# A change to a kernel

A Trainium2 kernel in raw Bass. Each change is traced through the code before it is run; then its result is given, and at the end why.

## The inputs

From the reference program:

~~~python
D_MODEL = 1024
BATCH = 1
SEQ = 512
DEPTH = 2
D_FF = 2816
N_MOD = 9
SSD_INNER = 1024
SSD_HEADDIM = 64
SSD_HEADS = SSD_INNER // SSD_HEADDIM
SSD_GROUPS = 2
SSD_STATE = 128
SSD_CONV = 5
SSD_CHUNK = 128
CONV_CH = SSD_INNER + 2 * SSD_GROUPS * SSD_STATE
MLA_HEADS = 8
QK_NOPE = 128
QK_ROPE = 64
V_DIM = 128
Q_LORA = 512
KV_LORA = 256
ATTN_WIDTH = MLA_HEADS * V_DIM
Q_BLOCK = 128
ROPE_THETA = 10000.0
IN_SPLITS = (SSD_INNER, CONV_CH, 2 * SSD_HEADS, Q_LORA, KV_LORA + QK_ROPE)
IN_COLS = sum(IN_SPLITS)
MIX_WIDTH = SSD_INNER + ATTN_WIDTH
EPS = 1e-6
kernel_name = 'hybrid_ssd_mla_macaron_encoder'
~~~

The reference program's inputs, by name, type and shape:

~~~text
x: float32 [1, 512, 1024]
c: float32 [1, 1024]
positions: int32 [1, 512]
ada_w: float32 [2, 1024, 9216]
ada_b: float32 [2, 9216]
norm_g: float32 [2, 3, 1024]
ffn_w_gate: float32 [2, 2, 1024, 2816]
ffn_w_up: float32 [2, 2, 1024, 2816]
ffn_w_down: float32 [2, 2, 2816, 1024]
w_in: float32 [2, 1024, 3424]
conv_w: float32 [2, 5, 1536]
conv_b: float32 [2, 1536]
dt_bias: float32 [2, 2, 16]
a_log: float32 [2, 2, 16]
d_skip: float32 [2, 16]
ssd_norm_g: float32 [2, 1024]
q_norm_g: float32 [2, 512]
w_q_b: float32 [2, 512, 1536]
kv_norm_g: float32 [2, 256]
w_kv_b: float32 [2, 256, 2048]
attn_norm_g: float32 [2, 1024]
w_out: float32 [2, 2048, 1024]
final_norm_g: float32 [1024]
~~~

## The kernel

This version passes the check below. Parts that the changes do not touch are left out, as marked.

~~~python
from contextlib import ExitStack
import numpy as np
import concourse.bass as bass
from concourse import mybir
F32 = mybir.dt.float32
F32R = mybir.dt.float32r
I32 = mybir.dt.int32
ACT = mybir.ActivationFunctionType
ALU = mybir.AluOpType
AXX = mybir.AxisListType.X
P = 128
DEPTH = 2
SEQ = 512
DM = 1024
DFF = 2816
KC = DM // P
FC = DFF // P
TC = SEQ // P
HEADS = 16
HD = 64
GRP = 2
# ... lines 22 to 24 left out
MH = 8
NOPE, ROPE, VD = 128, 64, 128
QL, KVL = 512, 256
QC, KVC = QL // P, KVL // P
# ... lines 29 to 32 left out
ITEM = 8 * P
UP_ITEMS = 2 * FC
DN_PER = 3
DN_ITEMS = KC * DN_PER
MX_ITEMS = 1 + CCH + 8 + QC + KVC + 1 + KC + 2 * 5 + KC
# ... lines 38 to 41 left out
I_DT, I_CONV, I_Z = 0, 1, 1 + CCH
I_QA = I_Z + 8
I_KV = I_QA + QC
I_KR = I_KV + KVC
I_OS = I_KR + 1
I_MLA = I_OS + KC
I_OA = I_MLA + 10
# ... lines 49 to 51 left out
P_SG = P_NG + 3 * KC
P_QG = P_SG + KC
P_KG = P_QG + QC
# ... lines 55 to 57 left out
P_AL = P_DB + 2 * HEADS
P_DS = P_AL + 2 * HEADS
# ... lines 60 to 66 stand in the diff
C3 = float(TWO_PI - C1 - C2)
# ... lines 68 to 70 left out
    def __init__(self, sem, per, first=0):
        self.sem, self.per, self.first = sem, per, first
    def at(self, layer, n):
        return layer * self.per + (self.first + n)
class Chain:
    def __init__(self, eng, sig, layer):
        self.eng, self.sig, self.layer, self.n = eng, sig, layer, 0
# ... lines 78 to 81 left out
def build_trunk(nc, xT, cT, pos, invf, consts, params, finalg, w_up, w_dn, w_mx, w_ada, out):
    ctx = ExitStack()
    base = -(-nc.sbuf_base // 32) * 32
    top = [base]
    def at(name, shape, dt, off):
        return nc.alloc_sbuf_tensor_at(name, shape, dt, offset=off)
# ... lines 88 to 96 left out
    hH = sb("h_hi", [P, KC, SEQ], F32R)
    hL = sb("h_lo", [P, KC, SEQ], F32R)
    raw = [sb(f"w_raw{j}", [P, ITEM]) for j in range(2)]
    wH = [sb(f"w_hi{j}", [P, ITEM], F32R) for j in range(2)]
    wL = [sb(f"w_lo{j}", [P, ITEM], F32R) for j in range(2)]
    cst = sb("consts_sb", [P, 5, P])
    triU, triL, ones, ident, perm = (cst[:, i, :] for i in range(5))
    cosT = sb("cosT", [P, SEQ])
    sinT = sb("sinT", [P, SEQ])
    par = sb("par", [P, NPAR])
    fing = sb("fing", [P, KC])
    mod = sb("mod", [P, 3, 3, KC])
# ... lines 109 to 114 stand in the diff
    ada_in = sb("ada_in", [P, 3, DM])
    acc = sb("ada_acc", [P, 3, DM])
    R0 = top[0]
    K = 1024
# ... lines 119 to 122 left out
    sqs = at("sq_sum", [P, SEQ], F32, R0 + 90 * K)
    prod = [ms, rstd]
    sq = at("scaled", [P, KC, SEQ], F32, R0)
    rawq = at("q_kv_raw", [P, 7, SEQ], F32, R0)
    zs = at("silu_z", [P, TC, DM], F32, R0 + 14 * K)
    xtok = at("x_tok", [P, TC, DM], F32, R0 + 30 * K)
    dec = at("decay", [P, 2, HEADS, P], F32, R0 + 46 * K)
    cbuf = at("conv_acc", [P, 2, SEQ], F32, R0 + 46 * K)
    xs = at("x_feat", [P, 2, SEQ], F32, R0 + 50 * K)
    xdt = at("x_dt", [P, 2, DM], F32, R0 + 62 * K)
    xw = at("x_w", [P, DM], F32, R0 + 70 * K)
# ... lines 134 to 140 stand in the diff
    cs3 = at("cs3", [P, 3, P], F32, R0 + 92 * K)
    assert R0 + 94 * K + 512 <= nc.sbuf_usable_end, (R0 + 94 * K + 512, nc.sbuf_usable_end)
    sbk = at("state_b", [P, 3, DM], F32, A0)
# ... lines 144 to 149 stand in the diff
    ofm = at("att_out", [P, MH, SEQ], F32, R0)
    qaH = at("qa_hi", [P, QC, SEQ], F32R, R0 + 16 * K)
    qaL = at("qa_lo", [P, QC, SEQ], F32R, R0 + 24 * K)
    ckH = at("ckv_hi", [P, KVC, SEQ], F32R, R0 + 32 * K)
    ckL = at("ckv_lo", [P, KVC, SEQ], F32R, R0 + 36 * K)
    krH = at("kr_hi", [P, SEQ], F32R, R0 + 40 * K)
    krL = at("kr_lo", [P, SEQ], F32R, R0 + 42 * K)
# ... lines 157 to 160 left out
    qnH = at("qn_hi", [P, 4, SEQ], F32R, R0 + 60 * K)
# ... lines 162 to 168 stand in the diff
    pr = at("probs", [P, 3, SEQ], F32, A0 + 16 * K)
    ms2, rstd2 = pr[:, 0, :], pr[:, 1, :]
    rt = [ms, rstd]
    sm = at("softmax_small", [P, 3, 4], F32, R0 + 92 * K)
    posi = at("pos_i", [P, SEQ], I32, R0)
# ... lines 174 to 179 stand in the diff
        return Signal(ctx.enter_context(nc.semaphore(name)), per, first)
    go = sem("go")
    passed = {e: sem(f"passed_{e}") for e in ("gp", "dve", "pe")}
    w_land = [sem(f"w_land{j}", 16 * NI // 2) for j in range(2)]
# ... lines 184 to 195 stand in the diff
    p_step = sem("prologue_step")
    trig_done = sem("trig_done")
    x_new = sem("x_new", 4 * KC, 2)
    sq_mul = sem("sq_mul", 3 * KC)
    sq_add = sem("sq_added", 3 * KC, KC + 1)
# ... lines 201 to 205 left out
    h_lo = sem("h_lo_done", 3 * KC)
# ... lines 207 to 209 left out
    ff_lo = sem("ff_lo_done", 2 * FC, 2)
# ... lines 211 to 214 left out
    trx = sem("x_transposed", len(TR))
# ... lines 216 to 221 stand in the diff
    cs_mm = sem("cs_mm", 1)
# ... lines 223 to 225 left out
    u_w = sem("xw_done", 6)
    st_mm = sem("state_mm", 6)
    st_up = sem("state_done", 6)
    cb_mm = sem("cb_mm", 1)
    cb_ok = sem("cb_masked_done", 1)
    r_land = [sem(f"rows_land{d}", 16 * TC) for d in range(2)]
    d_dif = sem("dif_done", 2 * TC)
    d_ex = sem("decay_exp", 2 * TC)
    m_ok = sem("m_done", 2 * TC)
    skip_x = sem("skip_x_done", TC)
    x_dt = sem("x_dt_done", 2 * TC)
    yd_mm = sem("ydiag_mm", TC)
    y_raw = sem("y_gated", TC)
    y_sq = sem("y_sq", 2 * TC)
    y_ms = sem("y_ms", TC)
    y_rs = sem("y_rs", TC)
# ... lines 242 to 245 left out
    y_lo = sem("y_lo_done", 2 * TC)
    l_sq = sem("lora_sq_done", 6)
    l_sum = sem("lora_sum", 2)
    l_ms = sem("lora_ms", 2)
    l_rs = sem("lora_rstd", 2)
    l_u = sem("lora_u", 6)
    l_hi = sem("lora_hi", 6)
    l_lo = sem("lora_lo", 6)
    rp_in = sem("rope_in", 5)
    rp_mm = sem("rope_rot", 5)
    rp_out = sem("rope_out", 5)
    rp_hi = sem("rope_hi", 5)
    rp_lo = sem("rope_lo", 5)
# ... lines 259 to 268 left out
    p_tr = sem("probs_T", MH * TC)
    p_hi = sem("pT_hi_done", MH * TC)
    p_lo = sem("pT_lo_done", MH * TC)
# ... lines 272 to 277 stand in the diff
    a_u = sem("att_u", MH)
    a_hi = sem("att_hi", MH)
    a_lo = sem("att_lo", MH)
# ... lines 281 to 288 left out
    def per_head(tile, d, c):
        col = (d * TC + c) * HEADS
        return tile[:, col:col + HEADS].unsqueeze(2).to_broadcast([P, HEADS, HD])
    def heads(t):
        return t.rearrange("p (h n) -> p h n", n=HD)
    @block.sync
# ... lines 295 to 301 stand in the diff
            src = w_ada[bass.ds(group * ADA_Q + (k * 3 + m), 1), :, :]
# ... lines 303 to 311 stand in the diff
                sp.dma_start(fing[:, :], finalg).then_inc(pos_land.sem, 16)
        with sp.Fori(0, DEPTH) as l:
            sp.wait_ge(x_new.sem, x_new.at(l, 0))
# ... lines 315 to 353 left out
        sp.wait_ge(stored.sem, 16)
    @block.gpsimd
    def _(gp):
# ... lines 357 to 362 stand in the diff
                gp.tensor_tensor(wL[slot][:, :], raw[slot][:, :], wH[slot][:, :],
                                 ALU.subtract).then_inc(w_lo.sem, 1)
# ... lines 365 to 368 left out
                gp.sem_inc(passed["gp"].sem, 1)
                gp.memset(acc[:, :, :], 0.0).then_inc(acc_zero.sem, 1)
            def ffn(j, first):
# ... lines 372 to 382 left out
                with gp.Fori(0, DN_ITEMS // 2 - 1) as i:
                    for q in range(2):
                        lo(i * 2 + (first + UP_ITEMS + 2 + q), q)
            ffn(0, 0)
# ... lines 387 to 414 stand in the diff
    @block.scalar
    def _(act):
# ... lines 417 to 422 left out
        with act.Fori(0, DEPTH) as l:
            def wait(sig, n):
                act.wait_ge(sig.sem, sig.at(l, n))
# ... lines 426 to 429 left out
            def root(dst, src, inverse, n, done):
                wait(inverse, n)
                act.activation(dst, src, ACT.Sqrt).then_inc(done.sem, 1)
# ... lines 433 to 458 left out
            def ahead(n):
                while issued[0] <= n:
                    m = FF_ITEMS + issued[0]
                    hi(m, m % 2, m // 2 + 1)
                    issued[0] += 1
            def used(n):
                ahead(n + 1)
# ... lines 466 to 471 stand in the diff
                    if s >= 2:
# ... lines 473 to 500 left out
            def load_rows(c):
                for d in range(2):
                    src = cs_dram[d:d + 1, :, c * P:(c + 1) * P].to_broadcast([P, HEADS, P])
                    act.dma_start(dec[:, d, :, :], src).then_inc(r_land[d].sem, 16)
            def decay_exp(c):
                for d in range(2):
                    wait(d_dif, 2 * c + d + 1)
                    act.activation(dec[:, d, :, :], dec[:, d, :, :], ACT.Exp).then_inc(d_ex.sem, 1)
            load_rows(0)
            for z in range(2):
                used(I_Z + 4 * z + 1)
                used(I_Z + 4 * z + 3)
# ... lines 513 to 556 stand in the diff
                for h in range(4):
                    act.activation(kH[:, h, :], ps[:, h, :], ACT.Copy).then_inc(k_hi.sem, 1)
                used(i0 + 1)
                for t in range(TC):
# ... lines 561 to 567 stand in the diff
                        act.activation(qnH[:, 2 * p + h, :], ps[:, 3 + 2 * p + h, :],
                                       ACT.Copy).then_inc(qn_hi.sem, 1)
                ahead(i0 + 6)
                for s in range(SOFT + 3):
# ... lines 572 to 583 left out
                    if 2 <= s < SOFT + 2:
                        m = n - 2
                        t = m % TC
                        wait(p_tr, m + 1)
# ... lines 588 to 597 stand in the diff
                act.activation(hH[:, c, :], ofm[:, c, :], ACT.Copy).then_inc(a_hi.sem, 1)
            ahead(MX_ITEMS - 1)
# ... lines 600 to 603 left out
    def _(dve):
# ... lines 605 to 608 left out
        def pro(ins):
# ... lines 610 to 632 stand in the diff
                pro(dve.tensor_scalar(ang[:, :], kk[:, :], invs[:, 0:1], None, ALU.mult))
                pro(dve.tensor_scalar(kk[:, :], ang[:, :], 1.0 / TWO_PI, ROUND, ALU.mult, ALU.add))
# ... lines 635 to 646 left out
        with dve.Fori(0, DEPTH) as l:
            do = Chain(dve, v_step, l)
            def wait(sig, n):
                dve.wait_ge(sig.sem, sig.at(l, n))
# ... lines 651 to 660 left out
            def mean(dst, bank, n, done):
                do(dve.tensor_scalar(dst, ps[:, bank, :], 1.0 / n, EPS, ALU.mult, ALU.add))
                dve.reciprocal(dst, dst).then_inc(done.sem, 1)
# ... lines 664 to 667 left out
                def lo(c):
                    wait(h_hi, n * KC + c + 1)
                    dve.scalar_tensor_tensor(hL[:, c, :], sq[:, c, :], mod[:, n, 0, c:c + 1],
                                             hH[:, c, :], ALU.add, ALU.subtract
                                             ).then_inc(h_lo.sem, 1)
# ... lines 673 to 682 left out
            def square(d, n, new):
                src = x[:, bass.ds(d, 1), :].rearrange("p a n -> p (a n)")
                wait(x_new, new)
                wait(sq_add, d + n * KC)
                dve.tensor_tensor(ms[:, :], src, src, ALU.mult).then_inc(sq_mul.sem, 1)
                wait(sq_mul, d + (n * KC + 1))
                dve.tensor_tensor(sqs[:, :], sqs[:, :], ms[:, :], ALU.add).then_inc(sq_add.sem, 1)
# ... lines 690 to 742 left out
            def halves(t):
# ... lines 744 to 752 stand in the diff
                dve.scalar_tensor_tensor(sab, sxr, -1.0, sxr, ALU.mult, ALU.max).then_inc(d_abs.sem, 1)
            def softplus_end():
# ... lines 755 to 765 left out
                for d in range(2):
                    ea = sea[:, d * HEADS:(d + 1) * HEADS].unsqueeze(1).to_broadcast([P, TC, HEADS])
                    last = dve.scalar_tensor_tensor(adv[:, d, :, :], dtv[:, d, :, :], -1.0, ea,
# ... lines 769 to 772 left out
            for s in range(CCH):
                wait(cen, s + 1)
                for k in (0, 1, 3, 4):
                    sh = k - KSZ // 2
                    a, b = max(0, -sh), min(SEQ, SEQ - sh)
                    ins = dve.scalar_tensor_tensor(
# ... lines 779 to 794 left out
            for d in range(2):
                for g in range(GRP):
                    tri = (triL if d else triU).unsqueeze(1).to_broadcast([P, TC, P])
                    ins = dve.tensor_tensor(cbm[:, d, :, g, :],
# ... lines 799 to 806 left out
            def weighted(d, c, n):
                if n:
                    wait(st_mm, n)
                dve.tensor_tensor(heads(xw[:, :]), heads(xtok[:, c, :]), per_head(uu, d, c),
                                  ALU.mult).then_inc(u_w.sem, 1)
            def bank2(b):
                return ps[:, b:b + 2, :].rearrange("p b n -> p (b n)")
            def add_state(dst, src, d, c, n):
                wait(st_mm, n + 1)
                if src is None:
                    dve.tensor_copy(dst, bank2(0)).then_inc(st_up.sem, 1)
                    return
                do(dve.tensor_tensor(heads(dst), heads(src), per_head(cdec, d, c), ALU.mult))
                dve.tensor_tensor(dst, dst, bank2(0), ALU.add).then_inc(st_up.sem, 1)
# ... lines 821 to 823 left out
            def differences(c):
                for d in range(2):
                    wait(r_land[d], 16 * (c + 1))
                    col = (d * TC + c) * HEADS
                    at_s = sxr[:, col:col + HEADS].unsqueeze(2).to_broadcast([P, HEADS, P])
# ... lines 829 to 849 stand in the diff
# ... lines 850 to 859 left out
# ... lines 860 to 871 stand in the diff
                        wait(y_lo, 2 * c + b)
                    gain = par[:, P_SG + 4 * b:P_SG + 4 * b + 4].unsqueeze(2).to_broadcast([P, 4, P])
# ... lines 874 to 877 left out
# ... lines 878 to 910 stand in the diff
                    wait(rp_lo, r)
                do(dve.tensor_tensor(rt[1][:, :], ps[:, 2, :], sinT[:, :], ALU.mult))
                do(dve.tensor_tensor(rt[0][:, :], rt[0][:, :], cosT[:, :], ALU.mult))
                dve.tensor_tensor(rt[0][:, :], rt[0][:, :], rt[1][:, :],
# ... lines 915 to 921 stand in the diff
                    dve.tensor_tensor(kL[:, h, :], ps[:, h, :], kH[:, h, :],
                                      ALU.subtract).then_inc(k_lo.sem, 1)
# ... lines 924 to 958 left out
            wait(a_sum, 1)
            mean(ms[:, :], 6, DM, a_ms)
# ... lines 961 to 967 stand in the diff
        dve.tensor_scalar(ms[:, :], ps[:, 6, :], 1.0 / DM, EPS,
                          ALU.mult, ALU.add).then_inc(p_step.sem, 1)
# ... lines 970 to 976 left out
    def _(pe):
        pe.sem_inc(w_used.sem, 2)
        pe.wait_ge(pos_land.sem, 64)
        def three(dst, aH, aL, bH, bL, first, last):
            pe.matmul(dst, aH, bH, start=first, stop=False)
            pe.matmul(dst, aH, bL, start=False, stop=False)
            return pe.matmul(dst, aL, bH, start=False, stop=last)
        with pe.Fori(0, DEPTH) as l:
            def wait(sig, n):
                pe.wait_ge(sig.sem, sig.at(l, n))
            def mod_vectors(g):
                wait(ada_done, ADA_Q * g)
                for q in range(3 * KC):
                    m, c = divmod(q, KC)
# ... lines 991 to 1002 stand in the diff
                          ).then_inc(n_sum.sem, 1)
            def blocks(dst, slot, n, rhsH, rhsL, k0=0, last=KC, width=P, off=0,
# ... lines 1005 to 1011 stand in the diff
                                k == 0, k == last - 1)
                return end
            def ffn(j, first):
# ... lines 1015 to 1018 left out
                with pe.Fori(0, FC // 2) as i:
                    for s in range(2):
                        for q in range(2):
                            free = sg_done if q == 0 else prod_done
# ... lines 1023 to 1032 stand in the diff
                        s, part = divmod(q, DN_PER)
                        if part == 0:
# ... lines 1035 to 1040 stand in the diff
            f = FF_ITEMS
            def ready(n):
                wait(w_lo, f + n + 1)
# ... lines 1044 to 1057 stand in the diff
                    if s >= 2:
# ... lines 1059 to 1064 stand in the diff
                    wait(csilu, c + 1)
# ... lines 1066 to 1092 left out
            def state(c, n):
                wait(u_w, n + 1)
                for g in range(GRP):
                    last = pe.matmul(ps[:, g, :], btok[:, c, g * NST:(g + 1) * NST],
                                     xw[:, g * SEQ:(g + 1) * SEQ], start=True, stop=True)
                last.then_inc(st_mm.sem, 1)
            wait(cs_cp, 1)
            for z in range(2):
                if z:
                    wait(z_ev, TC)
                for q in range(4):
# ... lines 1104 to 1113 left out
                    if n in (0, 2, 4):
# ... lines 1115 to 1151 stand in the diff
                        last = pe.matmul(ps[:, g, col:col + HD], dec[:, d, h, :],
# ... lines 1153 to 1158 stand in the diff
                for b in range(2):
                    for k in range(4):
                        col = (4 * b + k) * P
# ... lines 1162 to 1185 stand in the diff
                i0 = I_MLA + 5 * hg
# ... lines 1187 to 1190 left out
                for h in range(4):
                    for k in range(KVC):
                        w = slice((k * 4 + h) * P, (k * 4 + h + 1) * P)
                        last = three(ps[:, h, :], wH[slot][:, w], wL[slot][:, w],
                                     ckH[:, k, :], ckL[:, k, :], k == 0, k == KVC - 1)
                last.then_inc(w_used.sem, 1)
                slot = ready(i0 + 1)
                for t in range(TC):
                    tok = slice(t * P, (t + 1) * P)
                    for k in range(KVC):
                        w = slice(k * SEQ, (k + 1) * SEQ)
# ... lines 1202 to 1221 left out
                for s in range(SOFT + 3):
# ... lines 1223 to 1244 left out
                    if 2 <= s < SOFT + 2:
# ... lines 1246 to 1249 left out
                        for k in range(TC):
# ... lines 1251 to 1259 stand in the diff
def chunks(v, n):
# ... lines 1261 to 1299 left out
    for hg in range(2):
# ... lines 1301 to 1320 left out
        first = m % ROPE < ROPE // 2
# ... lines 1322 to 1364 left out
~~~

## The check

Each version is built for the chip and then run in the instruction-level simulator with its race detector on. The run must end, and the outputs must be finite and agree with the reference within bounds. A version can fail by a data race, a semaphore race, a deadlock, NaN or inf, wrong values, a read of memory that it has not written, or a refusal by the build. The simulator fills memory that was never written with NaN and refuses most reads of bytes that still belong to an earlier tile.

## Change 1, to the kernel above

~~~diff
--- before.py
+++ after.py
@@ -60,7 +60,7 @@
 NPAR = P_DS + HEADS
 DVE_STEPS = 179
 ADA_Q = 24
-PRO_ANGLES = KC - 1 + 12
+PRO_ANGLES = 12
 TWO_PI = 2 * np.pi
 C1 = 6.28125
 C2 = float(np.array([np.array([TWO_PI - C1], np.float32).view(np.int32)[0] & -4096], np.int32).view(np.float32)[0])
@@ -109,6 +109,7 @@
     csil = sb("csil", [P, KC])
     cin = sb("cin", [P, KC])
     invs = sb("invs", [P, 1])
+    MS0 = top[0]
     ms = sb("ms", [P, SEQ])
     rstd = sb("rstd", [P, SEQ])
     A0 = top[0]
@@ -134,7 +135,8 @@
     yb = at("y_buf", [P, DM], F32, R0 + 74 * K)
     bfm = at("b_feat", [P, GRP, SEQ], F32, R0 + 74 * K)
     btok = at("b_tok", [P, TC, GRP * NST], F32, R0 + 78 * K)
-    sf = at("state_f", [P, DM], F32, R0 + 82 * K)
+    sf = [at("state_f1", [P, DM], F32, R0 + 82 * K), at("state_f2", [P, DM], F32, MS0),
+          at("state_f3", [P, DM], F32, R0 + 78 * K)]
     yt = at("y_feat", [P, 4, P], F32, R0 + 86 * K)
     small = at("ssd_small", [P, 8, P], F32, R0 + 88 * K)
     dtt, adt, sxr, sab, sp1, sp2, uu, sea = (small[:, i, :] for i in range(8))
@@ -144,6 +146,7 @@
     cbm = at("cb_masked", [P, 2, TC, GRP, P], F32, A0 + 12 * K)
     cfm = at("c_feat", [P, GRP, SEQ], F32, A0 + 20 * K)
     csT = at("cs_rows", [HEADS, 2, SEQ], F32, R0 + 62 * K)
+    dtf = at("dt_feat", [2 * HEADS, SEQ], F32, R0 + 62 * K)
     yt2 = at("y_part", [P, DM], F32, R0 + 94 * K + 512)
     assert R0 + 98 * K + 512 <= nc.sbuf_usable_end, (R0 / K, nc.sbuf_usable_end)
     ssq = at("y_ssq", [P, 8], F32, R0 + 92 * K + 1536)
@@ -162,7 +165,8 @@
     qnL = at("qn_lo", [P, 4, SEQ], F32R, R0 + 68 * K)
     qrH = at("qr_hi", [P, 2, SEQ], F32R, R0 + 76 * K)
     qrL = at("qr_lo", [P, 2, SEQ], F32R, R0 + 80 * K)
-    asq = at("att_sq", [P, MH, SEQ], F32, R0 + 44 * K)
+    asq = at("att_sq", [P, SEQ], F32, R0 + 44 * K)
+    asum = at("att_sq_sum", [P, SEQ], F32, R0 + 46 * K)
     ptH = at("pT_hi", [P, TC, SEQ], F32R, A0)
     ptL = at("pT_lo", [P, TC, SEQ], F32R, A0 + 8 * K)
     lsq = at("lora_sq", [P, 6, SEQ], F32, A0)
@@ -174,6 +178,7 @@
     ang = at("ang", [P, SEQ], F32, R0 + 2 * K)
     kk = at("turns", [P, SEQ], F32, R0 + 4 * K)
     tmp = at("ang_tmp", [P, SEQ], F32, R0 + 6 * K)
+    pro_in = at("ada_in_more", [P, 3, DM], F32, R0 + 16 * K)
     ps = ctx.enter_context(nc.psum_tensor("banks", [P, 8, SEQ], F32))
     cs_dram = nc.dram_tensor("cs_rows_dram", (2, HEADS, SEQ), F32, kind="Internal").ap()
     def sem(name, per=0, first=0):
@@ -184,12 +189,14 @@
     w_hi = sem("w_hi", NI)
     w_lo = sem("w_lo", NI, 2)
     w_used = sem("w_used", NI, 2)
-    ada_land = [sem(f"ada_land{m}", 16 * ADA_Q, 16 * 8) for m in range(3)]
+    ada_land = [sem(f"ada_land{m}", 16 * ADA_Q, 16 * 4) for m in range(3)]
+    pro_land = [sem(f"ada_more_land{m}") for m in range(3)]
     ada_done = sem("ada_done", 3 * ADA_Q, ADA_Q + 3)
     acc_zero = sem("acc_zero", 3, 1)
     mod_sum = sem("mod_sum", 3)
     c_land = sem("c_land")
     x_land = sem("x_land")
+    x_sq = sem("x_squared")
     pos_land = sem("pos_land")
     par_land = sem("par_land", 16)
     csil_done = sem("csil_done")
@@ -216,6 +223,8 @@
     tev = sem("x_tok_done", len(TR))
     z_ev = sem("z_done", 2 * TC)
     q_ev = sem("q_raw_done", 7)
+    dt_cp = sem("dt_copied", 1)
+    dt_tr = sem("dt_transposed", 1)
     d_abs = sem("dt_abs", 1)
     d_exp = sem("dt_exp", 2)
     a_dt = sem("a_dt_done", 1)
@@ -272,6 +281,7 @@
     o_mm = sem("o_mm", MH)
     o_ev = sem("o_done", MH)
     a_sq = sem("att_sq_done", MH)
+    a_add = sem("att_sq_added", MH - 1)
     a_sum = sem("att_sum", 1)
     a_ms = sem("att_ms", 1)
     a_rs = sem("att_rstd", 1)
@@ -295,7 +305,6 @@
     def _(sp):
         sp.dma_start(cin[:, :], cT).then_inc(c_land.sem, 16)
         sp.dma_start(cst[:, :, :], consts).then_inc(pos_land.sem, 16)
-        sp.dma_start(x[:, :, :], xT).then_inc(x_land.sem, 16)
         def ada_piece(group, k, m, wait):
             sp.wait_ge(ada_done.sem, wait)
             sp.wait_ge(go.sem, 1)
@@ -303,9 +312,12 @@
             sp.dma_start(ada_in[:, m, :], rows(src)).then_inc(ada_land[m].sem, 16)
         for k in range(KC):
             for m in range(3):
-                if k:
-                    sp.wait_ge(ada_done.sem, 3 + 3 * (k - 1) + m + 1)
-                sp.dma_start(ada_in[:, m, :], w_ada[k * 3 + m, :, :]).then_inc(ada_land[m].sem, 16)
+                if k > 1:
+                    sp.wait_ge(ada_done.sem, 3 + 3 * (k - 2) + m + 1)
+                dst, land = (pro_in, pro_land) if k % 2 else (ada_in, ada_land)
+                sp.dma_start(dst[:, m, :], w_ada[k * 3 + m, :, :]).then_inc(land[m].sem, 16)
+            if k == 0:
+                sp.dma_start(x[:, :, :], xT).then_inc(x_land.sem, 16)
             if k == 1:
                 sp.dma_start(posi[:, :], pos.to_broadcast([P, SEQ])).then_inc(pos_land.sem, 16)
                 sp.dma_start(invs[:, :], invf).then_inc(pos_land.sem, 16)
@@ -357,6 +369,13 @@
         gp.sem_inc(go.sem, 1)
         gp.sem_inc(w_lo.sem, 2)
         gp.memset(acc[:, :, :], 0.0).then_inc(acc_zero.sem, 1)
+        gp.wait_ge(x_land.sem, 16)
+        gp.tensor_tensor(sqs[:, :], x[:, 0, :], x[:, 0, :], ALU.mult).then_inc(sq_add.sem, 2)
+        for c in range(1, KC):
+            gp.wait_ge(sq_add.sem, c + 1)
+            gp.tensor_tensor(ms[:, :], x[:, c, :], x[:, c, :], ALU.mult).then_inc(x_sq.sem, 1)
+            gp.wait_ge(x_sq.sem, c)
+            gp.tensor_tensor(sqs[:, :], sqs[:, :], ms[:, :], ALU.add).then_inc(sq_add.sem, 1)
         with gp.Fori(0, DEPTH) as l:
             def lo(n, slot):
                 gp.wait_ge(w_hi.sem, w_hi.at(l, n + 1))
@@ -387,28 +406,48 @@
             f = FF_ITEMS
             lo(f, 0)
             lo(f + 1, 1)
-            with gp.Fori(1, I_OS // 2 + 1) as i:
+            with gp.Fori(1, (I_QA + 5) // 2) as i:
                 for q in range(2):
                     lo(i * 2 + (f + q), q)
             def wait(sig, n):
                 gp.wait_ge(sig.sem, sig.at(l, n))
-            for c in range(TC):
-                if c < TC - 1:
-                    wait(st_mm, 4 + c)
-                elif c:
-                    wait(yd_mm, c)
-                skip = par[:, P_DS:P_DS + HEADS].unsqueeze(2).to_broadcast([P, HEADS, HD])
-                gp.tensor_tensor(heads(xw[:, :]), heads(xtok[:, c, :]), skip,
+            def skip(c):
+                gain = par[:, P_DS:P_DS + HEADS].unsqueeze(2).to_broadcast([P, HEADS, HD])
+                gp.tensor_tensor(heads(xw[:, :]), heads(xtok[:, c, :]), gain,
                                  ALU.mult).then_inc(skip_x.sem, 1)
-                if c < TC - 1:
-                    wait(yd_mm, c + 1)
-                    for d in range(2):
-                        gp.tensor_tensor(heads(xdt[:, d, :]), heads(xtok[:, c + 1, :]),
-                                         per_head(dtt, d, c + 1), ALU.mult).then_inc(x_dt.sem, 1)
-                if c < TC - 2:
-                    gp.tensor_tensor(heads(xw[:, :]), heads(xtok[:, c + 1, :]),
-                                     per_head(uu, 0, c + 1), ALU.mult).then_inc(u_w.sem, 1)
-            with gp.Fori(I_OS // 2 + 1, MX_ITEMS // 2) as i:
+            wait(st_mm, 6)
+            skip(0)
+            lo(f + I_QA + 5, (I_QA + 5) % 2)
+            lo(f + I_QA + 6, (I_QA + 6) % 2)
+            for c in range(1, TC):
+                wait(yd_mm, c)
+                skip(c)
+                for d in range(2):
+                    gp.tensor_tensor(heads(xdt[:, d, :]), heads(xtok[:, c, :]),
+                                     per_head(dtt, d, c), ALU.mult).then_inc(x_dt.sem, 1)
+                if c == 1:
+                    lo(f + I_OS, I_OS % 2)
+                    lo(f + I_OS + 1, (I_OS + 1) % 2)
+            with gp.Fori(I_OS // 2 + 1, I_MLA // 2 + 3) as i:
+                for q in range(2):
+                    lo(i * 2 + (f + q), q)
+            def square_heads(hg):
+                for h in range(4 * hg, 4 * hg + 4):
+                    wait(o_ev, h + 1)
+                    first = asum if h == 0 else asq
+                    gp.tensor_tensor(first[:, :], ofm[:, h, :], ofm[:, h, :],
+                                     ALU.mult).then_inc(a_sq.sem, 1)
+                    wait(a_sq, h + 1)
+                    if h:
+                        gp.tensor_tensor(asum[:, :], asum[:, :], asq[:, :],
+                                         ALU.add).then_inc(a_add.sem, 1)
+                        wait(a_add, h)
+            lo(f + I_MLA + 6, 0)
+            square_heads(0)
+            for n in range(I_MLA + 7, I_OA + 2):
+                lo(f + n, n % 2)
+            square_heads(1)
+            with gp.Fori(I_OA // 2 + 1, MX_ITEMS // 2) as i:
                 for q in range(2):
                     lo(i * 2 + (f + q), q)
             ffn(1, FF_ITEMS + MX_ITEMS)
@@ -466,6 +505,8 @@
                 wait(w_used, FF_ITEMS + n + 1)
             ahead(1)
             norm(1)
+            used(I_DT)
+            act.activation(dtf[:, :], ps[0:2 * HEADS, 4, :], ACT.Copy).then_inc(dt_cp.sem, 1)
             for s in range(CCH + 2):
                 if s < CCH:
                     used(I_CONV + s)
@@ -513,44 +554,53 @@
                 for t in range(TC):
                     act.activation(zs[:, t, z * SEQ:(z + 1) * SEQ], ps[:, 4 + t, :],
                                    ACT.Silu).then_inc(z_ev.sem, 1)
+            decay_exp(0)
             for q in range(7):
+                if q == 5:
+                    ahead(I_QA + q + 1)
+                    wait(yd_mm, 1)
+                    load_rows(1)
                 used(I_QA + q)
-                act.activation(rawq[:, q, :], ps[:, q % 2, :], ACT.Copy).then_inc(q_ev.sem, 1)
+                act.activation(rawq[:, q, :], ps[:, 2 + q % 2, :], ACT.Copy).then_inc(q_ev.sem, 1)
             ahead(I_OS + 1)
-            decay_exp(0)
             for c in range(TC):
-                if c + 1 < TC:
+                if 1 <= c < TC - 1:
                     wait(yd_mm, c + 1)
                     load_rows(c + 1)
+                if c == TC - 2:
+                    for q in range(6):
+                        act.activation(lsq[:, q, :], rawq[:, q, :], ACT.Square
+                                       ).then_inc(l_sq.sem, 1)
                 wait(y_raw, c + 1)
                 for g in range(GRP):
                     act.activation(yt2[:, g * SEQ:(g + 1) * SEQ], yb[:, g * SEQ:(g + 1) * SEQ],
                                    ACT.Square, accum_out=ssq[:, g:g + 1]).then_inc(y_sq.sem, 1)
-                root(ssq[:, 4:6], ssq[:, 2:4], y_ms, c + 1, y_rs)
                 if c + 1 < TC:
                     decay_exp(c + 1)
+                root(ssq[:, 4:6], ssq[:, 2:4], y_ms, c + 1, y_rs)
+                if c == TC - 1:
+                    root(rstd[:, :], ms[:, :], l_ms, 1, l_rs)
+                    root(rstd2, ms2, l_ms, 2, l_rs)
                 for b in range(2):
                     wait(y_f, 2 * c + b + 1)
                     act.activation(hH[:, 4 * b:4 * b + 4, c * P:(c + 1) * P], yt[:, :, :],
                                    ACT.Copy).then_inc(y_hi.sem, 1)
-            ahead(I_MLA + 1)
-            wait(y_lo, 2 * TC)
+            def rope(r, src, dst, item):
+                if r:
+                    wait(rp_lo, r)
+                act.activation(rt[0][:, :], src, ACT.Copy).then_inc(rp_in.sem, 1)
+                ahead(item)
+                wait(rp_out, r + 1)
+                act.activation(dst, rt[0][:, :], ACT.Copy).then_inc(rp_hi.sem, 1)
             for c in range(6):
-                act.activation(lsq[:, c, :], rawq[:, c, :], ACT.Square).then_inc(l_sq.sem, 1)
-            root(rstd[:, :], ms[:, :], l_ms, 1, l_rs)
-            root(rstd2, ms2, l_ms, 2, l_rs)
-            for c in range(6):
+                if c % 2 == 0:
+                    ahead(I_OS + 2 + c // 2)
                 wait(l_u, c + 1)
                 dst = qaH[:, c, :] if c < QC else ckH[:, c - QC, :]
                 act.activation(dst, rawq[:, c, :], ACT.Copy).then_inc(l_hi.sem, 1)
-            def rope(r, src, dst):
-                if r:
-                    wait(rp_lo, r)
-                act.activation(rt[0][:, :], src, ACT.Copy).then_inc(rp_in.sem, 1)
-                wait(rp_out, r + 1)
-                act.activation(dst, rt[0][:, :], ACT.Copy).then_inc(rp_hi.sem, 1)
+            ahead(I_OS + 5)
             wait(l_lo, 6)
-            rope(0, rawq[:, 6, :], krH[:, :])
+            rope(0, rawq[:, 6, :], krH[:, :], I_OS + 6)
             for hg in range(2):
                 i0 = I_MLA + 5 * hg
                 used(i0)
@@ -561,7 +611,7 @@
                     act.activation(vH[:, t, :], ps[:, 4 + t, :], ACT.Copy).then_inc(v_hi.sem, 1)
                 used(i0 + 2)
                 for p in range(2):
-                    rope(1 + 2 * hg + p, ps[:, p, :], qrH[:, p, :])
+                    rope(1 + 2 * hg + p, ps[:, p, :], qrH[:, p, :], i0 + 3)
                 for p in range(2):
                     used(i0 + 3 + p)
                     for h in range(2):
@@ -588,10 +638,6 @@
                         act.activation(ptH[:, :, t * P:(t + 1) * P],
                                        ps[:, 6 + m % 2, :].rearrange("p (k n) -> p k n", k=TC),
                                        ACT.Copy).then_inc(p_hi.sem, 1)
-            ahead(I_OA + 1)
-            wait(o_ev, MH)
-            for c in range(MH):
-                act.activation(asq[:, c, :], ofm[:, c, :], ACT.Square).then_inc(a_sq.sem, 1)
             root(rstd[:, :], ms[:, :], a_ms, 1, a_rs)
             for c in range(MH):
                 wait(a_u, c + 1)
@@ -610,23 +656,18 @@
             ins.then_inc(p_step.sem, 1)
             steps[0] += 1
             dve.wait_ge(p_step.sem, steps[0])
-        dve.wait_ge(x_land.sem, 16)
-        dve.tensor_tensor(sqs[:, :], x[:, 0, :], x[:, 0, :], ALU.mult).then_inc(sq_add.sem, 2)
-        for c in range(1, KC):
-            dve.wait_ge(sq_add.sem, c + 1)
-            pro(dve.tensor_tensor(ms[:, :], x[:, c, :], x[:, c, :], ALU.mult))
-            dve.tensor_tensor(sqs[:, :], sqs[:, :], ms[:, :], ALU.add).then_inc(sq_add.sem, 1)
         dve.wait_ge(csil_done.sem, 1)
         dve.wait_ge(acc_zero.sem, 1)
-        def ada_piece(m, scalar, landed, own):
+        def ada_piece(m, scalar, landed, own, piece=ada_in):
             for sig, n in (landed, own):
                 dve.wait_ge(sig.sem, n)
-            dve.scalar_tensor_tensor(acc[:, m, :], ada_in[:, m, :], scalar, acc[:, m, :],
+            dve.scalar_tensor_tensor(acc[:, m, :], piece[:, m, :], scalar, acc[:, m, :],
                                      ALU.mult, ALU.add).then_inc(ada_done.sem, 1)
         for k in range(KC):
             for m in range(3):
-                ada_piece(m, csil[:, k:k + 1], (ada_land[m], 16 * (k + 1)),
-                          (ada_done, 3 * k + m + 1))
+                ada_piece(m, csil[:, k:k + 1],
+                          ((pro_land if k % 2 else ada_land)[m], 16 * (k // 2 + 1)),
+                          (ada_done, 3 * k + m + 1), pro_in if k % 2 else ada_in)
             if k == 1:
                 dve.wait_ge(pos_land.sem, 64)
                 pro(dve.tensor_copy(kk[:, :], posi[:, :]))
@@ -744,9 +785,9 @@
                 return t.rearrange("p (d t h) -> p d t h", d=2, t=TC)
             dtv, adv, xrv = halves(dtt), halves(adt), halves(sxr)
             def softplus_start():
-                wait(w_used, f + I_DT + 1)
+                wait(dt_tr, 1)
                 for d in range(2):
-                    src = ps[:, 4, 0:P].rearrange("p (t d h) -> p d t h", d=2, t=TC)[:, d, :, :]
+                    src = ps[:, 5, 0:P].rearrange("p (t d h) -> p d t h", d=2, t=TC)[:, d, :, :]
                     bias = par[:, P_DB + d * HEADS:P_DB + (d + 1) * HEADS]
                     do(dve.tensor_tensor(xrv[:, d, :, :], src,
                                          bias.unsqueeze(1).to_broadcast([P, TC, HEADS]), ALU.add))
@@ -829,21 +870,23 @@
                     do(dve.tensor_tensor(dec[:, d, :, :], dec[:, d, :, :], at_s, ALU.subtract))
                     dve.tensor_scalar(dec[:, d, :, :], dec[:, d, :, :], 0.0, None,
                                       ALU.min).then_inc(d_dif.sem, 1)
-            def masked(c):
-                for d in range(2):
-                    wait(d_ex, 2 * c + d + 1)
-                    view = dec[:, d, :, :].rearrange("p (g h) n -> p g h n", g=GRP)
-                    cb = cbm[:, d, c, :, :].unsqueeze(2).to_broadcast([P, GRP, HEADS // GRP, P])
-                    dve.tensor_tensor(view, view, cb, ALU.mult).then_inc(m_ok.sem, 1)
+            def masked(c, d):
+                wait(d_ex, 2 * c + d + 1)
+                view = dec[:, d, :, :].rearrange("p (g h) n -> p g h n", g=GRP)
+                cb = cbm[:, d, c, :, :].unsqueeze(2).to_broadcast([P, GRP, HEADS // GRP, P])
+                dve.tensor_tensor(view, view, cb, ALU.mult).then_inc(m_ok.sem, 1)
             differences(0)
             for d in range(2):
                 dve.tensor_tensor(heads(xdt[:, d, :]), heads(xtok[:, 0, :]), per_head(dtt, d, 0),
                                   ALU.mult).then_inc(x_dt.sem, 1)
             weighted(0, 0, 3)
-            masked(0)
+            for d in range(2):
+                masked(0, d)
+            for c in range(TC - 1):
+                if c:
+                    weighted(0, c, 3 + c)
+                add_state(sf[c][:, :], sf[c - 1][:, :] if c else None, 0, c, 3 + c)
             for c in range(TC):
-                if c < TC - 1:
-                    add_state(sf[:, :], sf[:, :] if c else None, 0, c, 3 + c)
                 wait(yd_mm, c + 1)
                 part = bank2(0)
                 for d in range(2):
@@ -860,12 +903,19 @@
                 do(dve.tensor_scalar(ssq[:, 2:4], ssq[:, 0:2], 1.0 / SEQ, EPS, ALU.mult, ALU.add))
                 dve.reciprocal(ssq[:, 2:4], ssq[:, 2:4]).then_inc(y_ms.sem, 1)
                 if c + 1 < TC:
-                    masked(c + 1)
+                    masked(c + 1, 0)
+                else:
+                    wait(l_sum, 1)
+                    mean(ms[:, :], 4, QL, l_ms)
+                    wait(l_sum, 2)
+                    mean(ms2, 5, KVL, l_ms)
                 wait(y_rs, c + 1)
                 for g in range(GRP):
                     half = yb[:, g * SEQ:(g + 1) * SEQ]
                     dve.tensor_scalar(half, half, ssq[:, 4 + g:5 + g], None,
                                       ALU.mult).then_inc(y_nm.sem, 1)
+                if c + 1 < TC:
+                    masked(c + 1, 1)
                 for b in range(2):
                     wait(y_tr, 2 * c + b + 1)
                     if 2 * c + b:
@@ -878,33 +928,21 @@
                     put = (slice(None), slice(4 * b, 4 * b + 4), slice(c * P, (c + 1) * P))
                     dve.tensor_tensor(hL[put], yt[:, :, :], hH[put],
                                       ALU.subtract).then_inc(y_lo.sem, 1)
-            def mix_residual(first, squares=False):
-                if squares:
-                    do(dve.memset(sqs[:, :], 0.0))
-                for d in range(KC):
-                    wait(w_used, f + first + d + 1)
-                    dve.scalar_tensor_tensor(x[:, d, :], ps[:, 4 + d % 2, :], mod[:, 1, 2, d:d + 1],
-                                             x[:, d, :], ALU.mult, ALU.add).then_inc(x_new.sem, 1)
-                    if squares:
-                        square(d, 1, 2 * KC + d + 1)
-            mix_residual(I_OS)
+            def mix_residual(first, d, bank):
+                wait(w_used, f + first + d + 1)
+                dve.scalar_tensor_tensor(x[:, d, :], ps[:, bank + d % 2, :], mod[:, 1, 2, d:d + 1],
+                                         x[:, d, :], ALU.mult, ALU.add).then_inc(x_new.sem, 1)
             def scaled(src, gain, row, n, sig_u, sig_hi, sig_lo, dsts, count):
+                def lo(c):
+                    wait(sig_hi, c + 1)
+                    h, lo_ = dsts(c)
+                    dve.tensor_tensor(lo_, src[:, c, :], h, ALU.subtract).then_inc(sig_lo.sem, 1)
                 for c in range(n, n + count):
                     dve.scalar_tensor_tensor(src[:, c, :], src[:, c, :], gain(c), row,
                                              ALU.mult, ALU.mult).then_inc(sig_u.sem, 1)
-                    wait(sig_hi, c + 1)
-                    h, lo_ = dsts(c)
-                    dve.tensor_tensor(lo_, src[:, c, :], h, ALU.subtract).then_inc(sig_lo.sem, 1)
-            wait(l_sum, 1)
-            mean(ms[:, :], 6, QL, l_ms)
-            wait(l_sum, 2)
-            mean(ms2, 7, KVL, l_ms)
-            wait(l_rs, 1)
-            scaled(rawq, lambda c: par[:, P_QG + c:P_QG + c + 1], rstd[:, :], 0, l_u, l_hi, l_lo,
-                   lambda c: (qaH[:, c, :], qaL[:, c, :]), QC)
-            wait(l_rs, 2)
-            scaled(rawq, lambda c: par[:, P_KG + c - QC:P_KG + c - QC + 1], rstd2, QC,
-                   l_u, l_hi, l_lo, lambda c: (ckH[:, c - QC, :], ckL[:, c - QC, :]), KVC)
+                    if c > n:
+                        lo(c - 1)
+                lo(n + count - 1)
             def rope(r, dstH, dstL):
                 wait(rp_mm, r + 1)
                 if r:
@@ -915,7 +953,18 @@
                                   ALU.add).then_inc(rp_out.sem, 1)
                 wait(rp_hi, r + 1)
                 dve.tensor_tensor(dstL, rt[0][:, :], dstH, ALU.subtract).then_inc(rp_lo.sem, 1)
-            rope(0, krH[:, :], krL[:, :])
+            for d in range(KC):
+                mix_residual(I_OS, d, 6)
+                if d < 2:
+                    wait(l_rs, 1)
+                    scaled(rawq, lambda c: par[:, P_QG + c:P_QG + c + 1], rstd[:, :], 2 * d,
+                           l_u, l_hi, l_lo, lambda c: (qaH[:, c, :], qaL[:, c, :]), 2)
+                if d == 2:
+                    wait(l_rs, 2)
+                    scaled(rawq, lambda c: par[:, P_KG + c - QC:P_KG + c - QC + 1], rstd2, QC,
+                           l_u, l_hi, l_lo, lambda c: (ckH[:, c - QC, :], ckL[:, c - QC, :]), KVC)
+                if d == 4:
+                    rope(0, krH[:, :], krL[:, :])
             for hg in range(2):
                 for h in range(4):
                     wait(k_hi, 4 * hg + h + 1)
@@ -961,7 +1010,10 @@
             wait(a_rs, 1)
             scaled(ofm, lambda c: par[:, P_AG + c:P_AG + c + 1], rstd[:, :], 0, a_u, a_hi, a_lo,
                    lambda c: (hH[:, c, :], hL[:, c, :]), MH)
-            mix_residual(I_OA, True)
+            do(dve.memset(sqs[:, :], 0.0))
+            for d in range(KC):
+                mix_residual(I_OA, d, 4)
+                square(d, 1, 2 * KC + d + 1)
             ffn(1, FF_ITEMS + MX_ITEMS)
             assert do.n == DVE_STEPS, do.n
         dve.wait_ge(f_sum.sem, 1)
@@ -991,12 +1043,6 @@
                     last = pe.matmul(ps[:, 7, q:q + 1], acc[:, m, c * P:(c + 1) * P],
                                      ones[:, 0:1], start=True, stop=True)
                 last.then_inc(mod_sum.sem, 1)
-            def sum_features(bank, src, n, sig, base, done):
-                for c in range(n):
-                    wait(sig, base + c + 1)
-                    last = pe.matmul(ps[:, bank, :], ones, src[:, c, :],
-                                     start=(c == 0), stop=(c == n - 1))
-                last.then_inc(done.sem, 1)
             def sum_squares(n):
                 wait(sq_add, n * KC)
                 pe.matmul(ps[:, 6, :], ones, sqs[:, :], start=True, stop=True
@@ -1005,7 +1051,7 @@
                        arrive=None):
                 for b in range(n):
                     if arrive is not None:
-                        wait(h_lo, arrive + b + 1)
+                        wait(arrive[0], arrive[1] + b + 1)
                     w = slice(b * width + off, b * width + off + P)
                     k = k0 + b
                     end = three(dst, wH[slot][:, w], wL[slot][:, w], rhsH[:, k, :], rhsL[:, k, :],
@@ -1023,10 +1069,9 @@
                             wait(free, i * 2 + (FC * j + s - 1))
                             wait(w_lo, i * 4 + (first + 2 * s + q + 1))
                             blocks(ps[:, 2 * q + s, :], q, KC, hH, hL,
-                                   arrive=None if s or q else 2 * j * KC).then_inc(w_used.sem, 1)
+                                   arrive=None if s or q else (h_lo, 2 * j * KC)).then_inc(w_used.sem, 1)
                 if j == 0:
                     mod_vectors(1)
-                wait(ff_lo, FC * (j + 1))
                 pe.sem_inc(passed["pe"].sem, 1)
                 with pe.Fori(0, KC // 2) as i:
                     for q in range(6):
@@ -1035,6 +1080,7 @@
                             wait(x_new, i * 2 + (3 * KC * j + s - 1))
                         wait(w_lo, i * 6 + (first + UP_ITEMS + q + 1))
                         n = min(8, FC - 8 * part)
+                        wait(ff_lo, FC * j + 8 * part + n)
                         blocks(ps[:, 4 + s, :], q % 2, n, ffH, ffL, 8 * part,
                                FC).then_inc(w_used.sem, 1)
             ffn(0, 0)
@@ -1044,14 +1090,12 @@
                 return n % 2
             mod_vectors(2)
             sum_squares(1)
-            wait(h_lo, 2 * KC)
             slot = ready(I_DT)
-            for t in range(TC):
-                for k in range(KC):
-                    w = slice(k * 32, k * 32 + 32)
-                    tok = slice(t * P, (t + 1) * P)
-                    last = three(ps[:, 4, t * 32:(t + 1) * 32], hH[:, k, tok], hL[:, k, tok],
-                                 wH[slot][:, w], wL[slot][:, w], k == 0, k == KC - 1)
+            for k in range(KC):
+                wait(h_lo, KC + k + 1)
+                w = slice(k * 2 * HEADS, (k + 1) * 2 * HEADS)
+                last = three(ps[0:2 * HEADS, 4, :], wH[slot][:, w], wL[slot][:, w],
+                             hH[:, k, :], hL[:, k, :], k == 0, k == KC - 1)
             last.then_inc(w_used.sem, 1)
             for s in range(CCH + 2):
                 if s < CCH:
@@ -1059,6 +1103,13 @@
                         wait(conv, s - 1)
                     slot = ready(I_CONV + s)
                     blocks(ps[:, s % 2, :], slot, KC, hH, hL).then_inc(w_used.sem, 1)
+                if s == 0:
+                    wait(dt_cp, 1)
+                    for t in range(TC):
+                        last = pe.transpose(ps[:, 5, t * 2 * HEADS:(t + 1) * 2 * HEADS],
+                                            dtf[:, t * P:(t + 1) * P],
+                                            ident[0:2 * HEADS, 0:2 * HEADS])
+                    last.then_inc(dt_tr.sem, 1)
                 if s - 2 in TR:
                     c = s - 2
                     n = TR.index(c)
@@ -1115,37 +1166,24 @@
                         if n:
                             wait(st_up, n // 2)
                         state(3 - n // 2, n // 2)
-            wait(st_up, 3)
-            for q in range(7):
-                if q >= 2:
-                    wait(q_ev, q - 1)
-                slot = ready(I_QA + q)
-                blocks(ps[:, q % 2, :], slot, KC, hH, hL).then_inc(w_used.sem, 1)
-            wait(z_ev, 2 * TC)
-            wait(q_ev, 7)
-            wait(cb_ok, 1)
-            for c in range(TC):
+            def off_diagonal(c):
                 tok = slice(c * P, (c + 1) * P)
                 if c:
                     wait(y_raw, c)
                 for d in range(2):
                     if c == (TC - 1 if d else 0):
                         continue
-                    src = sbk[:, c, :] if d else sf[:, :]
-                    if not d:
-                        wait(st_up, 3 + c)
+                    src = sbk[:, c, :] if d else sf[c - 1][:, :]
                     for g in range(GRP):
-                        last = pe.matmul(ps[:, 2 + 2 * d + g, :], cfm[:, g, tok],
-                                         src[:, g * SEQ:(g + 1) * SEQ], start=True, stop=True)
-                if c < TC - 1:
-                    state(c, 3 + c)
-                    wait(st_up, 4 + c)
+                        pe.matmul(ps[:, 2 + 2 * d + g, :], cfm[:, g, tok],
+                                  src[:, g * SEQ:(g + 1) * SEQ], start=True, stop=True)
                 wait(skip_x, c + 1)
                 for g in range(GRP):
                     pe.matmul(ps[:, g, :], ident, xw[:, g * SEQ:(g + 1) * SEQ],
                               start=True, stop=False)
+            def diagonal(c):
+                wait(x_dt, 2 * c + 2)
                 wait(m_ok, 2 * c + 2)
-                wait(x_dt, 2 * c + 2)
                 for h in range(HEADS):
                     g, col = divmod(h * HD, SEQ)
                     for d in range(2):
@@ -1153,6 +1191,7 @@
                                          xdt[:, d, h * HD:(h + 1) * HD],
                                          start=False, stop=(h % 8 == 7 and d == 1))
                 last.then_inc(yd_mm.sem, 1)
+            def transposed(c):
                 wait(y_nm, 2 * c + 2)
                 if c:
                     wait(y_lo, 2 * c)
@@ -1162,24 +1201,49 @@
                         last = pe.transpose(ps[:, 6 + b, k * P:(k + 1) * P], yb[:, col:col + P],
                                             ident)
                     last.then_inc(y_tr.sem, 1)
-            def out_half(first, new):
-                for d in range(KC):
-                    wait(x_new, new + d - 1)
-                    slot = ready(first + d)
-                    blocks(ps[:, 4 + d % 2, :], slot, KC, hH, hL).then_inc(w_used.sem, 1)
-            wait(y_lo, 2 * TC)
-            out_half(I_OS, KC)
-            for c in range(6):
-                wait(l_sq, c + 1)
-                bank, k, n = (6, c, QC) if c < QC else (7, c - QC, KVC)
-                last = pe.matmul(ps[:, bank, :], ones, lsq[:, c, :], start=(k == 0), stop=(k == n - 1))
-                if k == n - 1:
-                    last.then_inc(l_sum.sem, 1)
+            wait(cb_ok, 1)
+            for q in range(7):
+                if q >= 2:
+                    wait(q_ev, q - 1)
+                slot = ready(I_QA + q)
+                blocks(ps[:, 2 + q % 2, :], slot, KC, hH, hL).then_inc(w_used.sem, 1)
+                if q < 3:
+                    wait(st_up, 3 + q)
+                    state(q, 3 + q)
+                if q == 4:
+                    wait(st_up, 6)
+                    wait(z_ev, 2 * TC)
+                    off_diagonal(0)
+                    diagonal(0)
+            wait(q_ev, 7)
+            for c in range(TC):
+                if c + 1 < TC:
+                    off_diagonal(c + 1)
+                    transposed(c)
+                    diagonal(c + 1)
+                else:
+                    for q in range(6):
+                        wait(l_sq, q + 1)
+                        bank, k, n = (4, q, QC) if q < QC else (5, q - QC, KVC)
+                        last = pe.matmul(ps[:, bank, :], ones, lsq[:, q, :],
+                                         start=(k == 0), stop=(k == n - 1))
+                        if k == n - 1:
+                            last.then_inc(l_sum.sem, 1)
+                    transposed(c)
             def rotate(r):
                 wait(rp_in, r + 1)
                 pe.matmul(ps[:, 2, :], perm, rt[0][:, :], start=True, stop=True
                           ).then_inc(rp_mm.sem, 1)
-            rotate(0)
+            def out_half(first, new, bank, arrive=None):
+                for d in range(KC):
+                    wait(x_new, new + d - 1)
+                    slot = ready(first + d)
+                    blocks(ps[:, bank + d % 2, :], slot, KC, hH, hL,
+                           arrive=None if d else arrive).then_inc(w_used.sem, 1)
+                    if first == I_OS and d == 4:
+                        rotate(0)
+            wait(y_lo, 2 * TC)
+            out_half(I_OS, KC, 6)
             wait(l_lo, 6)
             wait(rp_lo, 1)
             for hg in range(2):
@@ -1251,9 +1315,9 @@
                             last = pe.transpose(ps[:, 6 + m % 2, k * P:(k + 1) * P],
                                                 pr[:, m % 3, k * P:(k + 1) * P], ident)
                         last.then_inc(p_tr.sem, 1)
-            sum_features(6, asq, MH, a_sq, 0, a_sum)
-            wait(a_lo, MH)
-            out_half(I_OA, 2 * KC)
+            wait(a_add, MH - 1)
+            pe.matmul(ps[:, 6, :], ones, asum[:, :], start=True, stop=True).then_inc(a_sum.sem, 1)
+            out_half(I_OA, 2 * KC, 4, (a_lo, 0))
             ffn(1, FF_ITEMS + MX_ITEMS)
         pe.wait_ge(sq_add.sem, sq_add.at(DEPTH, 0))
         pe.matmul(ps[:, 6, :], ones, sqs[:, :], start=True, stop=True).then_inc(f_sum.sem, 1)
~~~

### Trace

1. Inventory in diff order.
- PRO_ANGLES drops KC-1 steps. MS0 names the start of ms/rstd.
- sf becomes three tiles (R0+82K, MS0, R0+78K). dtf sits at R0+62K. asq shrinks to 2 KiB and asum is added at R0+46K. pro_in is at R0+16K.
- Semaphores: ada_land first=64, pro_land, x_sq, dt_cp, dt_tr, a_add.
- SP alternates ada_in/pro_in and loads x later. GpSimd takes the first squares, skip(c), and head squares among its lo items.
- ACT: dtf copy, early decay_exp(0), rawq from banks 2/3, early lsq, roots at c=3, rope with ahead.
- DVE: softplus reads bank 5, masked is split, forward states come first, lora work goes inside the I_OS residual.
- PE: dt in bank 4 then transposes to bank 5, states between q items, off_diagonal/diagonal/transposed pipelined, I_OS in banks 6/7, ff_lo waited per part.

2. Prologue pieces. For k=0,2,4,6 ada_land reaches 16,32,48,64, matching `16 * (k // 2 + 1)` and first=64. pro_land does the same for odd k. Refilling at k=2, m=0 waits ada_done 4, the count after piece (0,0) above the initial 3. At k=7, m=2 it waits 21, which is piece (5,2). pro_in covers R0+16K..28K, clear of posi..tmp at R0..8K.

3. First squares. sq_add gets 2, then seven ones: 9 = KC+1, its first. At c=1 the wait is 2 and x_sq wait is 1; at c=7 they are 8 and 7. Each product in ms is read before it is replaced. Seven `pro` calls leave DVE and PRO_ANGLES falls by seven. The removed x_land wait on DVE is covered through sq_add and the PE sum.

4. dt. The output is `ps[0:2 * HEADS, 4, :]`, 32 partitions by 512 fp32, one bank; the weight slice is 128x32. Each transpose takes [32,128] with a 32x32 identity to [128,32] at column 32t, the old layout. PE waits dt_cp, ACT raises it after w_used of I_DT, and DVE waits dt_tr. Conv item 0 needs no later DVE work, so no cycle forms. dtf (62K..64K) is dead before csT, which follows softplus. The bank of the TR transposes is in omitted lines.

5. Items: I_QA=21, I_OS=28, I_MLA=36, I_OA=46, MX_ITEMS=54. GpSimd issues 0,1; 2..25; 26,27; 28,29; 30..41; 42; 43..47; 48..53. None is missing or doubled, and slots alternate.

6. Forward states. DVE does weighted(0,0,3), masked(0), then c=0,1,2. u_w reaches 6, st_mm 6, st_up 6. PE state(q,3+q) waits st_up 3+q and u_w 4+q. Bank pair 0/1 is read by add_state before st_up, and q items use banks 2/3. Does masked(0) block on ACT? decay_exp(0) now precedes the q loop, and differences(0) needs only load_rows(0).

7. Does sf[2] overwrite btok (78K..82K)? add_state at c=2 waits st_mm 6, raised by the last btok matmul. sf[1] covers 4 KiB, ms and rstd. Its last PE read, off_diagonal(2), precedes yd_mm 3; DVE writes ms only after yd_mm 4. TensorE matmuls complete in program order, as the Trainium skill's TensorE page states, so the later increment covers that read.

8. Start of output, q=4. PE waits st_up 6, z_ev 8 and skip_x 1. GpSimd reaches skip(0) after lo(25), whose w_hi comes at ACT q=3, and st_mm 6. diagonal(0) needs x_dt 2 and m_ok 2, both from DVE. ACT q=5 converts item 27, needing item 25 used, which precedes diagonal(0); then yd_mm 1 permits load_rows(1). No cycle. hH is rewritten only after ACT has waited for item 27.

9. Middle trip, c=1. off_diagonal(2) waits y_raw 2 and skip_x 3 (GpSimd after yd_mm 2). ACT at c=1 waits yd_mm 2, which needs m_ok 4. masked(1,1) follows y_rs 1 and precedes DVE's y_tr wait. ACT runs decay_exp(1) before that root, with rows loaded. transposed(0) precedes diagonal(1), so y_f reaches ACT. This closes, given that differences(c+1), omitted, precedes the mask as it must.

10. Last trips. At c=2 ACT waits yd_mm 3 before writing lsq over sbk (12 KiB at A0). off_diagonal(3) reads only sf[2]. At c=3 PE sums into banks 4/5; off_diagonal(3) waited y_raw 3. ms2/rstd2 at A0+16K..20K overlap cbm d=1; yd_mm 4 implies m_ok 8, so those reads are over.

11. I_OS half. PE waits y_lo 8, freeing banks 6/7. DVE handles residual 0, lora 0,1; residual 1, lora 2,3; residual 2, lora 4,5; residual 3; residual 4, rope. ACT's ahead(30), (31), (32), (33) need items 28..31 used. Each needs at most the residual before it, which DVE issues ahead of the lora step. rope raises rp_in before ahead(34); PE rotates after item 32. No deadlock. qaH/qaL overlap zs/xtok, dead by y_raw 4 and yd_mm 4.

12. `do` count: two lora means, two non-first add_states and one sqs memset, as before; 179 stands. The new lo(c-1) order in scaled follows l_u of c, and ACT waits l_u in the same order.

13. Head squares. a_sq counts 8, a_add 7; add h waits a_sq h+1, and the next square waits a_add h. PE waits 7, then uses bank 6 after all o_ev, hence after its probability readers. GpSimd holds item 43 until o_ev 4, but hg 0 needs only items up to 42. Is R0+44K..48K free during attention? asq previously held exactly 44K..60K, but was written after o_ev 8. The tiles kH, kL, vH, vL are defined in omitted lines; four of 8 KiB equal the 32 KiB of hH+hL, idle then, but two would also fit 44K..60K. The printed lines do not decide; this stays the largest risk.

14. Down projection. ff_lo targets are FC*j+8, +16, +22, each before the chunks read. `passed["pe"]` now rises before ff_lo finishes. Up matmuls read hH/hL and mod_vectors is reported by mod_sum. The final half waits a_lo per chunk on d=0 and reads all chunks afterwards.

15. Weighing: every printed chain closes. The riskiest new access is asum/asq during attention, ordered on printed lines by o_ev, a_sq and a_add, with placement unseen. The riskiest printed reuse is sf[2] over btok, closed by `wait(st_mm, n + 1)`. The forecast is a pass.

Verdict before the run: it passes the check (chance of passing: 69 in 100).

### Result

The version failed with a data race.

~~~text
PsumBankConflict: PSUM bank conflict (core 0): PE WRITE(banks) and the earlier DVE READ(banks) both use PSUM bank 6, partitions 0-31, and nothing orders them: the earlier instruction is DVE instruction #390 and engine PE is only synchronized with DVE instructions through #389.
Prior Instruction I-3848 : DVE TensorScalarPtr wait:S[w_used]>=R[DVE_tmp_3845] out=[dt.float32@x_res_49_set+3072:[[4096, 128], [1, 512]]] in=[dt.float32@banks_set+3072:[[4096, 128], [1, 512]], dt.float32@mod_63_set+46:[[72, 128], [1, 1]], dt.float32@x_res_49_set+3072:[[4096, 128], [1, 512]]] op0=AluOpType.mult reverse0=False op1=AluOpType.add reverse1=False apply_transpose=False is_tensor_scalar_addr=False is_scalar_tensor_tensor=True is_tensor_tensor_scan=False negate_second_output=False  update:S[x_new]++1
Current Instruction I-6918 :  PE Matmult out=[dt.float32@banks_set+3072:[[4096, 128], [1, 512]]] in=[dt.float32r@w_hi1_55_set:[[1024, 128], [1, 512]], dt.float32r@ckv_hi_103_set+256:[[1024, 128], [1, 128]]] start_tensor_calc=True stop_tensor_calc=False tile_size=(128, 128) tile_position=(0, 0) 
~~~

## Trying a fix

Offset 3072 in `banks` is bank 6, and 3072 in `x` is d=6. DVE #390 is therefore `mix_residual(I_OS, 6, 6)`. The PE write has `ckH` tokens from 256 as its stationary operand: the value matmul of t=2, into bank 4+2=6. In `out_half`, d=7 waits for x_new KC+6, which counts residuals 0 to 5 (through #389). Before the change, rope 0 came after all eight residuals, so `wait(rp_lo, 1)` covered them. The change issues it after residual 4 and moves the output into banks 6/7, so residuals 6 and 7 stay unordered. Bank 7 has the same gap at t=3. One x_new wait for 2*KC before the head groups covers both. Moving rope back, with ACT's `ahead` raised to item 35 so that residual 7 can run first, would cure it too, but would undo an intended overlap. The `I_OA` half is followed by `ffn`, which has its own x_new waits.

~~~diff
--- before.py
+++ after.py
@@ -1247,4 +1247,5 @@
             wait(l_lo, 6)
             wait(rp_lo, 1)
+            wait(x_new, 2 * KC)
             for hg in range(2):
                 i0 = I_MLA + 5 * hg
~~~

x_new at 2*KC means the first feed-forward's eight residuals and all eight of I_OS, beyond the initial 2, so both bank reads precede the value matmuls. No cycle forms: residual 7 needs only item 35, which PE has already issued. No counter or step total changes. The remaining risk is what the first fault hid: `asq` and `asum` at R0+44K to 48K during attention, where the left-out key and value tiles could lie. Chance of passing: 66 in 100.

The patched version passed the check.

The pass bears out the cause: with the x_new wait, banks 6 and 7 are both ordered. It was not run on a chip. It is a cure, slightly wider than needed: k uses banks 0 to 3, so the wait could stand before the v loop, and the k matmuls lose their overlap with residuals 6 and 7. "needs only item 35" is false: residual 7 also follows `rope(0, krH[:, :], krL[:, :])` on DVE, which `wait(rp_lo, 1)` already covers.

## Why change 1 failed

The deciding rule, in the message and the Trainium skill's PSUM page, is that two engines on one bank and quadrant need ordering. The chip does not arbitrate, so a late DVE read could collide or see v data. Before the change, all of the lora work on DVE also followed `mix_residual(I_OS)`, so `wait(l_lo, 6)` protected the residual reads even without the rope.

The trace in hindsight. Step 11 went wrong. It lists the residuals as far as "residual 4, rope" and concludes "No deadlock". Apart from the SBUF overlap of qaH/qaL, it asked only who waits for whom, and it checked banks 6/7 only on entry ("freeing banks 6/7"). The last residuals and the next PE writer of those banks were never taken.

The printed code shows where that writer puts v: ACT's `act.activation(vH[:, t, :], ps[:, 4 + t, :], ACT.Copy)` reads it from banks 4 to 7. The weight chain does not help: it depends on `w_used`, which PE raises itself, not on the residual's read.

Step 15's "every printed chain closes" is therefore false as a claim of ordering. Its riskiest places, asum/asq and sf[2], were not where the failure arose, and the patched version passed with both unchanged. The item numbers of step 5 recount correctly.

To carry over. When a consumer's work is interleaved with other work that used to follow it, recount which of its last reads the later semaphores still cover. Then find the next access by another engine to each PSUM bank that the change moved it to.
